# A change to a kernel

A Trainium2 kernel in raw Bass. Each change is traced through the code before it is run; then its result is given, and at the end why.

## The inputs

From the reference program:

~~~python
D_MODEL = 1024
BATCH = 1
SEQ = 512
DEPTH = 1
D_MIX = D_MODEL
MLSTM_WIDTH = D_MIX // 2
N_MLSTM_HEADS = 4
HEAD_DIM = MLSTM_WIDTH // N_MLSTM_HEADS
POOL_WIDTH = D_MIX - MLSTM_WIDTH
POOL_WINDOWS = (2, 4, 8, 16)
N_POOL_GROUPS = len(POOL_WINDOWS)
POOL_GROUP_DIM = POOL_WIDTH // N_POOL_GROUPS
CONV_WIDTH = 4
CHUNK = 64
D_FF = 2816
EPS = 1e-6
OFF_QK = 0
OFF_V = 2 * MLSTM_WIDTH
OFF_O = 3 * MLSTM_WIDTH
OFF_G = 4 * MLSTM_WIDTH
OFF_P = OFF_G + 2 * N_MLSTM_HEADS
D_IN_PROJ = OFF_P + POOL_WIDTH
kernel_name = "hymba_mlstm_pool_macaron"
_drawn_inputs = setup_inputs
def setup_inputs(seed: int = 0) -> dict:
    key = jax.random.key(seed)
    ks = jax.random.split(key, 24)
    nrm = lambda k, shape, scale: jax.random.normal(k, shape, jnp.float32) * scale
    gain = lambda k, shape: 1.0 + 0.1 * jax.random.normal(k, shape, jnp.float32)
    col_scale = jnp.ones((D_IN_PROJ,), jnp.float32).at[OFF_G:OFF_P].set(0.1)
    w_in = nrm(ks[5], (DEPTH, D_MODEL, D_IN_PROJ), D_MODEL ** -0.5) * col_scale
    b_i = nrm(ks[6], (DEPTH, N_MLSTM_HEADS), 0.1)
    b_f = jnp.linspace(3.0, 6.0, N_MLSTM_HEADS, dtype=jnp.float32)[None, :] + nrm(ks[7], (DEPTH, N_MLSTM_HEADS), 0.1)
    return {
        "x": nrm(ks[0], (BATCH, SEQ, D_MODEL), 1.0),
        "ffn1_norm": gain(ks[1], (DEPTH, D_MODEL)),
        "ffn1_w_gate": nrm(ks[2], (DEPTH, D_MODEL, D_FF), D_MODEL ** -0.5),
        "ffn1_w_up": nrm(ks[3], (DEPTH, D_MODEL, D_FF), D_MODEL ** -0.5),
        "ffn1_w_down": nrm(ks[4], (DEPTH, D_FF, D_MODEL), D_FF ** -0.5),
        "mix_norm": gain(ks[8], (DEPTH, D_MODEL)),
        "w_in": w_in,
        "b_gates": jnp.concatenate([b_i, b_f], axis=-1),
        "conv_w": nrm(ks[9], (DEPTH, CONV_WIDTH, 2 * MLSTM_WIDTH), CONV_WIDTH ** -0.5),
        "conv_b": nrm(ks[10], (DEPTH, 2 * MLSTM_WIDTH), 0.01),
        "mh_norm": gain(ks[11], (DEPTH, MLSTM_WIDTH)),
        "pool_w": nrm(ks[12], (DEPTH, N_POOL_GROUPS, POOL_GROUP_DIM, POOL_GROUP_DIM), POOL_GROUP_DIM ** -0.5),
        "pool_scale": gain(ks[13], (DEPTH, POOL_WIDTH)),
        "w_out": nrm(ks[14], (DEPTH, D_MIX, D_MODEL), D_MIX ** -0.5),
        "ffn2_norm": gain(ks[15], (DEPTH, D_MODEL)),
        "ffn2_w_gate": nrm(ks[16], (DEPTH, D_MODEL, D_FF), D_MODEL ** -0.5),
        "ffn2_w_up": nrm(ks[17], (DEPTH, D_MODEL, D_FF), D_MODEL ** -0.5),
        "ffn2_w_down": nrm(ks[18], (DEPTH, D_FF, D_MODEL), D_FF ** -0.5),
        "final_norm": gain(ks[19], (D_MODEL,)),
    }
def setup_inputs(seed=0):
    import zlib
    import numpy as np
    out = dict(_drawn_inputs(seed))
    spreads = {}
    factors = {'conv_b': 24.57}
    for name, (base, spread) in spreads.items():
        noise = np.random.default_rng([zlib.crc32(name.encode()), seed]).standard_normal(out[name].shape)
        drawn = base * np.exp(spread * noise) if base else spread * noise
        out[name] = __import__('jax').numpy.asarray(drawn.astype(out[name].dtype))
    for name, factor in factors.items():
        out[name] = (out[name] * factor).astype(out[name].dtype)
    return out
~~~

## The kernel

This version passes the check below. Parts that the changes do not touch are left out, as marked.

~~~python
from contextlib import ExitStack
import numpy as np
import concourse.bass as bass
from concourse import mybir
F32 = mybir.dt.float32
F32R = mybir.dt.float32r
I32 = mybir.dt.int32
ALU = mybir.AluOpType
ACT = mybir.ActivationFunctionType
P = 128
T = 512
D = 1024
KD = D // P
FF = 2816
FB = FF // P
HEADS = 4
TB = T // P
EPS = 1e-6
K_SCALE = float(P) ** -0.5
WINDOWS = (2, 4, 8, 16)
MAXWIN = 16
TINY = 1e-37
RSQRT_SEED = float(0x5F3759DF)
UNIT = 8 * P
SLOTS = 4
RAWS = 2
DN_UNITS = 3
UP1 = 0
DN1 = UP1 + 2 * FB
MIX = DN1 + DN_UNITS * KD
QK_UNIT = [MIX + i for i in (1, 2, 3, 4, 6, 7, 9, 10)]
V_UNIT = [MIX + i for i in (5, 8, 11, 12)]
O_UNIT = MIX + 13
PL_UNIT = O_UNIT + HEADS
WO_UNIT = PL_UNIT + HEADS
UP2 = WO_UNIT + KD
DN2 = UP2 + 2 * FB
N_UNITS = DN2 + DN_UNITS * KD
WARMUPS = 3
STEPS = 12
HSTEPS = STEPS + 3
V_GAIN = 0
V_CONVW = V_GAIN + 4 * KD
V_CONVB = V_CONVW + 4 * KD
V_MH = V_CONVB + KD
V_PSC = V_MH + HEADS
V_BG = V_PSC + HEADS
V_MEAN_D = V_BG + 1
V_MEAN_H = V_MEAN_D + 1
V_INV = V_MEAN_H + 1
N_VEC = V_INV + HEADS * MAXWIN
S_OFF = {0: 0, 1: 512, 3: 896, 2: 1024}
S_COLS = 1280
def build_layer(nc, weights, pool_w, x_t, vecs, consts, out):
    ctx = ExitStack()
    with ctx:
        def sb(name, shape, dt=F32):
            return ctx.enter_context(nc.sbuf_tensor(name, shape, dt))
        def sem(name):
            return ctx.enter_context(nc.semaphore(name))
# ... lines 61 to 68 left out
        QK, VB, SC, PO, PW, NM, SEL = 0, 8, 12, 15, 17, 18, 19
# ... lines 70 to 82 left out
        dcol = sb("dcol", [P, TB])
        cols = sb("cols", [P, 2 * TB * HEADS])
        emcol = sb("emcol", [P, TB * HEADS])
        em2 = sb("em2", [P, TB * HEADS])
        ps = ctx.enter_context(nc.psum_tensor("ps", [P, 8, T], F32))
        ccol, mcol = cols[:, 0:TB * HEADS], cols[:, TB * HEADS:]
        gs, us = (work[:, 0], work[:, 1]), (work[:, 2], work[:, 3])
        sq, ssq = (work[:, 2], work[:, 3]), work[:, 4]
# ... lines 91 to 100 left out
        p_lo = act_lo[:, SC:SC + 3].rearrange("p a n -> p (a n)")[:, 0:S_COLS]
        ps_sc = ps[:, 2:5].rearrange("p a n -> p (a n)")[:, 0:S_COLS]
        ps_num, ps_col, ps_rep = ps[:, 5], ps[:, 6], ps[:, 7]
        qk_bank = (1, 4, 3)
        v_bank = (5, 6, 7, 0)
        r_bank = (2, 7, 7, 7)
        def proj_bank(i):
            return (1 + i) % 2
# ... lines 109 to 121 left out
        qk_silu, qk_hi_made, qk_made = sem("qk_silu"), sem("qk_hi_made"), sem("qk_made")
        g_dve, g_act, cm_made, cols_made = sem("g_dve"), sem("g_act"), sem("cm_made"), sem("cols_made")
        v_hi_made, v_made = sem("v_hi_made"), sem("v_made")
        o_scaled, o_made = sem("o_scaled"), sem("o_made")
# ... lines 126 to 135 left out
        def scalar_of(col):
            return vec[:, col:col + 1]
        def f32(ap):
            return ap.bitcast(F32)
        @block.sync
        def _(sp):
            def load_x(d):
                sp.dma_start(x[:, d], x_t[d * P:(d + 1) * P]).then_inc(x_in[d], 16)
            def load(n, k):
                sp.dma_start(raw[:, k % RAWS], weights[bass.ds(n, 1)].rearrange("a p n -> p (a n)")
                             ).then_inc(raw_in[k % RAWS], 16)
# ... lines 147 to 168 left out
        def _(pe):
            def three_passes(acc, hi, lo, m_hi, m_lo, first, last):
                pe.matmul(acc, hi, m_hi, start=first, stop=False)
                pe.matmul(acc, hi, m_lo, start=False, stop=False)
                return pe.matmul(acc, lo, m_hi, start=False, stop=last)
            def weight(n, tile):
                s = n % SLOTS
                return w_hi[:, s, tile * P:(tile + 1) * P], w_lo[:, s, tile * P:(tile + 1) * P]
            def column_block(n, seen, acc, before=None, m_hi=xg_hi, m_lo=xg_lo):
                if seen is not None:
                    pe.wait_ge(lo_made, seen + 1)
                for k in range(KD):
                    if before is not None:
                        before(k)
                    mm = three_passes(acc, *weight(n, k), m_hi[:, k], m_lo[:, k], k == 0, k == KD - 1)
                mm.then_inc(unit_used, 1)
            def first_blocks(k):
                if k % 2 == 0:
                    pe.wait_ge(*((first_lo, k // 2 + 1) if k < 6 else (lo_made, 1)))
                pe.wait_ge(xg_made, k + 1)
            def mean_columns(stage):
                pe.wait_ge(ssq_made, KD * (stage + 1))
                for tb in range(TB):
                    mm = pe.matmul(ps_rep[:, tb:tb + 1], ssq[:, tb * P:(tb + 1) * P],
                                   scalar_of(V_MEAN_D), start=True, stop=True)
                mm.then_inc(ms_made, 1)
            def replicate(stage):
                pe.wait_ge(diag_made, stage + 1)
                pe.matmul(ps_rep, ones[:], diag, start=True, stop=True).then_inc(rep_made, 1)
            def ffn_up(base, p, stage):
                def step(f, j, first=False):
                    n = base + 2 * j
                    if not first or j >= 2:
                        pe.wait_ge(up_scaled, p * FB + f - 1)
                    if first and j == 0 and stage == 0:
                        column_block(n, None, ps[:, 0], first_blocks)
                    elif first and j == 0:
                        column_block(n, base, ps[:, 0], lambda k: pe.wait_ge(xg_made, KD * stage + k + 1))
                    elif first and j == 1:
                        column_block(n, base + 2, ps[:, 2], lambda k: mean_columns(stage) if k == 4 else None)
                    else:
                        column_block(n, f * 2 + base, ps[:, 2 * (j % 2)])
                    rep = (lambda k: replicate(stage) if k == 5 else None) if first and j == 1 else None
                    column_block(n + 1, f * 2 + (base + 1), ps[:, 2 * (j % 2) + 1], rep)
                step(0, 0, True)
                step(1, 1, True)
# ... lines 215 to 217 left out
            def ffn_down(base, p, out_stage):
                def step(d, j):
                    acc = ps[:, 4 + j % 2]
                    pe.wait_ge(ssq_made, d + (KD * (out_stage + 1) - 1))
                    for f in range(FB):
# ... lines 223 to 236 left out
            def mixer():
                def spread(h):
                    bank = ps[:, r_bank[h]]
                    if h == 1:
                        pe.wait_ge(v_made, TB)
                    elif h >= 2:
                        pe.wait_ge(r_copied, h)
                    if h == 3:
                        pe.wait_ge(hm_made, h - 2)
                    for part in neg_m:
                        mm = pe.matmul(bank, sel[:, h * P:(h + 1) * P], part, start=part is neg_m[0],
                                       stop=part is neg_m[1])
                    mm.then_inc(r_rep, 1)
                def scores(h):
                    if h == 0:
                        pe.wait_ge(cols_made, 2)
                        pe.wait_ge(r_copied, 1)
                        pe.wait_ge(u_made, 2 * HEADS)
# ... lines 255 to 265 left out
                def values(h):
# ... lines 267 to 277 left out
                    for tb in range(TB):
                        for S in range(tb + 1):
                            at = S_OFF[S] + (tb - S) * P
                            for part in (p_hi, p_lo):
                                mm = pe.matmul(ps_col[:, 2 * tb:2 * tb + 2], part[:, at:at + P], ones_r[:, :],
                                               start=(S == 0 and part is p_hi), stop=(S == tb and part is p_lo))
                    mm.then_inc(num_made, 1)
                def head_mean(h):
                    pe.wait_ge(sqn_made, h + 1)
                    pe.wait_ge(hcol_step, HSTEPS * h + 1)
                    for tb in range(TB):
                        mm = pe.matmul(ps_col[:, 8 + tb:9 + tb], sqn[:, tb * P:(tb + 1) * P],
                                       scalar_of(V_MEAN_H), start=True, stop=True)
                    mm.then_inc(ms_h, 1)
                def head_rep(h):
                    pe.wait_ge(hdiag_made, h + 1)
                    pe.wait_ge(r_copied, min(h + 3, HEADS))
                    pe.matmul(ps_rep, ones[:], diag, start=True, stop=True).then_inc(h_rep, 1)
                def proj(i, mean_of=None, rep_of=None):
                    n = O_UNIT + i
                    if i == 1:
                        pe.wait_ge(v_made, TB)
# ... lines 300 to 303 left out
                    def before(k):
                        if k == 4 and mean_of is not None:
                            head_mean(mean_of)
                        if k == 2 and rep_of is not None:
                            head_rep(rep_of)
                    column_block(n, n, ps[:, proj_bank(i)], before)
                def pool_mix(i):
                    g = HEADS - 1 - i
                    if i == 0:
                        pe.wait_ge(pw_made, 1)
                        pe.wait_ge(p_made, HEADS)
                    if i >= 2:
                        pe.wait_ge(pmx_made, i - 1)
                    pe.wait_ge(pool_made, i + 1)
                    at = slice(g * P, (g + 1) * P)
                    three_passes(ps[:, 2 + i % 2], act_hi[:, PW, at], act_lo[:, PW, at],
                                 act_hi[:, PO + i % 2], act_lo[:, PO + i % 2], True, True).then_inc(pm_made, 1)
                column_block(MIX, MIX, ps[:, 2], lambda k: pe.wait_ge(xg_made, KD + k + 1))
                mean_columns(1)
                for n in range(MIX + 1, O_UNIT):
                    if n in QK_UNIT:
                        i = QK_UNIT.index(n)
                        if i >= 3:
                            pe.wait_ge(u_made, i - 2)
                        column_block(n, n, ps[:, qk_bank[i % 3]])
                        if i == 0:
                            replicate(1)
                        continue
                    i = V_UNIT.index(n)
                    pe.wait_ge(lo_made, n + 1)
                    for kk in range(2):
# ... lines 335 to 337 left out
                        for tb in range(TB):
                            xh = xg_hi[:, k, tb * P:(tb + 1) * P]
                            xl = xg_lo[:, k, tb * P:(tb + 1) * P]
                            mm = three_passes(ps[:, v_bank[tb]], xh, xl, wh, wl, k == 0, k == KD - 1)
                    mm.then_inc(unit_used, 1)
                    if i == 2:
                        pe.wait_ge(cm_made, 1)
                        pe.wait_ge(u_made, 6)
                        for what in range(2):
                            rows = arena[0:HEADS, 1 if what == 0 else 3]
                            for tb in range(TB):
                                at = 4 * (4 * what + tb)
                                mm = pe.transpose(ps[:, 3, at:at + 4], rows[:, tb * P:(tb + 1) * P],
                                                  ident[0:HEADS, 0:HEADS])
                        mm.then_inc(cols_made, 1)
                        spread(0)
                scores(0)
                for h in range(HEADS):
                    proj(h, h - 1 if h else None)
                    if h + 1 < HEADS:
                        scores(h + 1)
# ... lines 359 to 371 left out
                def part(d, ks, first=False, last=False):
                    for k in ks:
                        if k >= HEADS:
                            pe.wait_ge(pmx_made, 2 * HEADS - k)
                        mm = three_passes(ps[:, 4 + d], *weight(WO_UNIT + d, k), act_hi[:, QK + k], act_lo[:, QK + k],
                                          first and k == ks[0], last and k == ks[-1])
                    if last:
                        mm.then_inc(unit_used, 1)
# ... lines 380 to 391 left out
                for d in range(2, KD):
                    n = WO_UNIT + d
                    if d >= 4:
                        pe.wait_ge(x_new, KD + d - 3)
                    column_block(n, n, ps[:, 4 + d % 4],
                                 m_hi=act_hi[:, QK:QK + KD], m_lo=act_lo[:, QK:QK + KD])
            pe.wait_ge(ones_made, 1)
# ... lines 399 to 410 left out
        def _(act):
            act.preload_act_table_set("silu_and_others")
            def split_hi(k, seen, loads, first=False):
                act.wait_ge(raw_in[k % RAWS], loads * 16)
                if not first:
                    act.wait_ge(unit_used, seen - (SLOTS - 1))
                act.activation(w_hi[:, k % SLOTS], raw[:, k % RAWS], ACT.Copy).then_inc(hi_made, 1)
            def prep_x(d, stage):
                if stage == 0:
                    act.wait_ge(x_in[d], 16)
                else:
                    act.wait_ge(x_new, KD * (stage - 1) + d + 1)
                if stage < 3:
                    act.activation(xg_hi[:, d], x[:, d], ACT.Copy, scale=scalar_of(V_GAIN + stage * KD + d)
                                   ).then_inc(xhi_made, 1)
            def square_x(d, stage):
                n = KD * stage + d
                if n >= 2:
                    act.wait_ge(ssq_made, n - 1)
                act.activation(sq[n % 2], x[:, d], ACT.Square).then_inc(sq_made, 1)
            def ffn_up(base, p):
                def step(f, j):
                    n = base + 2 * j
                    split_hi(n + SLOTS, f * 2 + (base + SLOTS), f + ((base + SLOTS) // 2 + 1))
                    act.wait_ge(gate_scaled, f + (p * FB + 1))
                    act.activation(gs[j % 2], gs[j % 2], ACT.Silu).then_inc(silu_made, 1)
                    split_hi(n + SLOTS + 1, f * 2 + (base + SLOTS + 1), f + ((base + SLOTS + 1) // 2 + 1))
                step(0, 0)
                step(1, 1)
                with act.Fori(1, FB // 2) as it:
                    step(it * 2, 2)
                    step(it * 2 + 1, 3)
            def out_blocks(base, per, stage):
                for d in range(KD):
                    for i in range(per):
                        n = base + per * d + SLOTS + i
                        if n < N_UNITS:
                            split_hi(n, n, n // RAWS + 1)
                    prep_x(d, stage)
                    square_x(d, stage)
            def mixer():
                nxt = [MIX + SLOTS]
                def split_next():
                    split_hi(nxt[0], nxt[0], nxt[0] // RAWS + 1)
                    nxt[0] += 1
                split_next()
                act.preload_act_table_set("natural_log_exp_and_others")
                fr = slice(32, 32 + HEADS)
                act.wait_ge(g_dve, 1)
                act.activation(arena[fr, 1], arena[fr, 0], ACT.Abs, bias=vec[fr, V_BG:V_BG + 1]).then_inc(g_act, 1)
                act.wait_ge(g_act, 1)
                act.activation(arena[fr, 1], arena[fr, 1], ACT.Exp, scale=-1.0).then_inc(g_act, 1)
                act.wait_ge(g_act, 2)
                act.activation(arena[fr, 1], arena[fr, 1], ACT.Ln, bias=ones[fr, 0:1]).then_inc(g_act, 1)
                def finish_qk(i):
                    h, is_k = i // 2, i % 2
                    act.wait_ge(conv_done, i + 1)
                    act.activation(work[:, 2 + i % 2], work[:, 2 + i % 2], ACT.Silu).then_inc(qk_silu, 1)
                    act.wait_ge(qk_silu, i + 1)
                    act.activation(act_hi[:, QK + h + HEADS * is_k], work[:, 2 + i % 2], ACT.Copy,
                                   scale=K_SCALE if is_k else 1.0).then_inc(qk_hi_made, 1)
                def copy_r(h):
                    act.wait_ge(r_rep, h + 1)
                    if h >= 2:
                        act.wait_ge(r_diag_made, h - 1)
                    act.activation(r_all[h % 2], ps[:, r_bank[h]], ACT.Copy).then_inc(r_copied, 1)
                pending = None
                for n in range(MIX + 1, O_UNIT - 1):
                    if n in QK_UNIT:
                        i = QK_UNIT.index(n)
                        act.wait_ge(u_made, i + 1)
                        if i >= 2:
                            act.wait_ge(qk_made, i - 1)
                        b = i // 2 + HEADS * (i % 2)
                        act.activation(work[:, 2 + i % 2], work[:, i % 2], ACT.Identity,
                                       bias=scalar_of(V_CONVB + b), scale=scalar_of(V_CONVW + 4 * b + 3)
                                       ).then_inc(conv0, 1)
                    else:
                        if n == V_UNIT[2]:
                            copy_r(0)
                        finish_qk(pending)
                        pending = None
                    split_next()
                    if pending is not None:
                        finish_qk(pending)
                    pending = i if n in QK_UNIT else None
                act.wait_ge(cols_made, 2)
                act.activation(emcol[:], mcol, ACT.Exp, scale=-1.0).then_inc(cols_made, 1)
                def gate(h):
                    act.wait_ge(o_scaled, h + 1)
                    act.activation(gate_of[h % 2], gate_of[h % 2], ACT.Sigmoid).then_inc(o_made, 1)
                def weights_of(h):
                    act.wait_ge(r_copied, h + 1)
                    if h == 0:
                        act.wait_ge(cols_made, 2)
                    else:
                        act.wait_ge(p_split, h)
                    for S in range(TB - 1):
                        act.activation(probs[:, S_OFF[S] + P:S_OFF[S] + T - S * P],
                                       r_all[h % 2][:, (S + 1) * P:T], ACT.Exp,
                                       bias=ccol[:, 4 * S + h:4 * S + h + 1])
                    act.wait_ge(r_diag_made, h + 1)
                    for S in range(TB):
                        ins = act.activation(probs[:, S_OFF[S]:S_OFF[S] + P], r_diag[:, S * P:(S + 1) * P],
                                             ACT.Exp, bias=ccol[:, 4 * S + h:4 * S + h + 1])
                    ins.then_inc(e_made, 1)
                def probs_hi(h):
                    act.wait_ge(p_made, h + 1)
                    if h >= 1:
                        act.wait_ge(num_made, h)
                    act.activation(p_hi, probs, ACT.Copy).then_inc(p_hi_made, 1)
                def square_num(h):
                    act.wait_ge(num_made, h + 1)
                    if h >= 1:
                        act.wait_ge(h_rep, h)
                    act.activation(sqn, ps_num, ACT.Square).then_inc(sqn_made, 1)
                def mixed_hi(h):
                    act.wait_ge(hm_made, h + 1)
                    act.activation(act_hi[:, QK + h], t1, ACT.Copy).then_inc(mix_hi_made, 1)
                def pool_hi(i):
                    act.wait_ge(pool_done, i + 1)
                    if i >= 2:
                        act.wait_ge(pm_made, i - 1)
                    act.activation(act_hi[:, PO + i % 2], pool_sums[i % 2][(HEADS - i) % 2], ACT.Copy).then_inc(pool_hi_made, 1)
                def pool_mixed_hi(i):
                    g = HEADS - 1 - i
                    act.wait_ge(pm_made, i + 1)
                    act.activation(act_hi[:, QK + HEADS + g], ps[:, 2 + i % 2], ACT.Copy,
                                   scale=scalar_of(V_PSC + g)).then_inc(pmx_hi, 1)
                weights_of(0)
                for tb in range(TB):
                    act.wait_ge(unit_used, V_UNIT[3] + 1)
                    act.activation(act_hi[:, VB + tb], ps[:, v_bank[tb]], ACT.Copy, scale=rcol[:, tb:tb + 1]
                                   ).then_inc(v_hi_made, 1)
                probs_hi(0)
                act.wait_ge(qk_made, 2 * HEADS)
                copy_r(1)
                split_next()
                act.wait_ge(pw_in, 16)
                act.activation(act_hi[:, PW], arena[:, 4], ACT.Copy).then_inc(pw_hi_made, 1)
                weights_of(1)
                for h in range(HEADS):
                    if h:
                        square_num(h - 1)
                        if h + 1 < HEADS:
                            copy_r(h + 1)
                        probs_hi(h)
                        if h + 1 < HEADS:
                            weights_of(h + 1)
                    gate(h)
                    split_next()
                    if h:
                        mixed_hi(h - 1)
                square_num(HEADS - 1)
                split_next()
                mixed_hi(HEADS - 1)
                split_next()
                pool_hi(0)
                split_next()
                pool_hi(1)
                pool_mixed_hi(0)
                pool_hi(2)
                split_next()
                pool_mixed_hi(1)
                pool_hi(3)
                pool_mixed_hi(2)
                pool_mixed_hi(3)
                assert nxt[0] == WO_UNIT + SLOTS
            for i in range(4):
                part = slice(2 * P * i, 2 * P * (i + 1))
                act.wait_ge(first_in[i] if i < 3 else raw_in[0], 16)
                act.activation(w_hi[:, 0, part], raw[:, 0, part], ACT.Copy).then_inc(first_hi if i < 3 else hi_made, 1)
                if i == 0:
                    act.wait_ge(vec_in, 16)
                prep_x(i, 0)
            for d in range(4, KD):
                if d == 6:
                    split_hi(1, 1, 1, True)
                prep_x(d, 0)
            square_x(0, 0)
            square_x(1, 0)
            split_hi(2, 2, 2, True)
            for d in range(2, KD):
                square_x(d, 0)
            split_hi(3, 3, 2, True)
            ffn_up(UP1, 0)
            out_blocks(DN1, DN_UNITS, 1)
            mixer()
            out_blocks(WO_UNIT, 1, 2)
            ffn_up(UP2, 1)
            out_blocks(DN2, DN_UNITS, 3)
        @block.gpsimd
        def _(pool):
            for i, t in enumerate((ident, ones, mask)):
                pool.dma_start(t[:], consts[i]).then_inc(const_in, 16)
            pool.dma_start(arena[:, 4], pool_w).then_inc(pw_in, 16)
            pool.wait_ge(const_in, 16 * 3)
            for h in range(HEADS):
                pool.wait_ge(r_copied, h + 1)
                if h == 0:
                    pool.wait_ge(cols_made, 1)
                else:
                    pool.wait_ge(e_made, h)
# ... lines 614 to 632 left out
        def _(dve):
            def split_lo(k, seen):
                dve.wait_ge(hi_made, seen + 1)
                dve.tensor_tensor(w_lo[:, k % SLOTS], raw[:, k % RAWS], f32(w_hi[:, k % SLOTS]),
                                  ALU.subtract).then_inc(lo_made, 1)
            def split_xg(d, stage):
                dve.wait_ge(xhi_made, KD * stage + d + 1)
                dve.scalar_tensor_tensor(xg_lo[:, d], x[:, d], scalar_of(V_GAIN + stage * KD + d),
                                         f32(xg_hi[:, d]), ALU.mult, ALU.subtract).then_inc(xg_made, 1)
            def add_square(d, stage):
                n = KD * stage + d
                dve.wait_ge(sq_made, n + 1)
                if d == 0:
                    dve.wait_ge(ssq_zero, stage + 1)
                else:
                    dve.wait_ge(ssq_made, n)
                dve.tensor_tensor(ssq, ssq, sq[n % 2], ALU.add).then_inc(ssq_made, 1)
            def clear_squares(stage):
                if stage:
                    dve.wait_ge(ms_made, stage)
                dve.memset(ssq, 0.0).then_inc(ssq_zero, 1)
            def rsqrt(step, count):
                def then(ins):
                    nonlocal count
                    ins.then_inc(step, 1)
                    count += 1
                    dve.wait_ge(step, count)
                then(dve.tensor_scalar(ycol[:].bitcast(I32), acol[:].bitcast(I32), 1, None, ALU.logical_shift_right))
                then(dve.tensor_scalar(ycol[:].bitcast(I32), ycol[:].bitcast(I32), -1.0, RSQRT_SEED, ALU.mult, ALU.add))
                for _ in range(3):
# ... lines 663 to 666 left out
            def make_diag(signal):
                for tb in range(TB):
                    ins = dve.tensor_scalar(diag[:, tb * P:(tb + 1) * P], ident[:], ycol[:, tb:tb + 1], None, ALU.mult)
                ins.then_inc(signal, 1)
            def inverse_rms(stage):
                base = STEPS * stage
                dve.wait_ge(ms_made, stage + 1)
                dve.tensor_scalar(acol[:], ps_rep[:, 0:TB], EPS, None, ALU.add).then_inc(col_step, 1)
                dve.wait_ge(col_step, base + 1)
                done = rsqrt(col_step, base + 1)
                assert done == base + STEPS
                if stage == 1:
                    dve.tensor_copy(rcol[:], ycol[:])
                make_diag(diag_made)
            def take_rinv(stage):
                dve.wait_ge(rep_made, stage + 1)
                dve.tensor_copy(rinv[:], ps_rep).then_inc(rinv_made, 1)
                dve.wait_ge(rinv_made, stage + 1)
            def ffn_up(base, p):
                def step(f, j):
                    n = base + 2 * j
                    g, u = gs[j % 2], us[j % 2]
                    G, U = ps[:, 2 * (j % 2)], ps[:, 2 * (j % 2) + 1]
# ... lines 690 to 699 left out
                    dve.wait_ge(prod_made, f + (p * FB + 1))
                    dve.tensor_scalar(hi, u, 1.0, None, ALU.mult).then_inc(act_hi_made, 1)
                    dve.wait_ge(act_hi_made, f + (p * FB + 1))
                    dve.tensor_tensor(lo, u, f32(hi), ALU.subtract).then_inc(act_made, 1)
# ... lines 704 to 708 left out
            def out_blocks(base, per, stage, factor, banks):
                for d in range(KD):
# ... lines 711 to 714 left out
                    dve.wait_ge(unit_used, n + per)
                    dve.scalar_tensor_tensor(x[:, d], ps[:, 4 + d % banks], factor, x[:, d],
                                             ALU.mult, ALU.add).then_inc(x_new, 1)
                    if n + SLOTS + per - 1 < N_UNITS:
# ... lines 719 to 723 left out
            def mixer():
                nxt = [MIX + SLOTS]
                def split_next():
                    split_lo(nxt[0], nxt[0])
                    nxt[0] += 1
                inverse_rms(1)
                take_rinv(1)
                R = slice(0, HEADS)
                fr = slice(32, 32 + HEADS)
                gsc, lf = arena[:, 0], arena[:, 2]
                def gates_in():
                    dve.tensor_tensor(arena[0:36, 0], ps[0:36, 2], rinv[0:36, :], ALU.mult).then_inc(g_dve, 1)
                    dve.wait_ge(g_dve, 1)
                    dve.tensor_scalar(lf[fr], gsc[fr], vec[fr, V_BG:V_BG + 1], 0.0, ALU.add, ALU.min).then_inc(g_dve, 1)
                    dve.tensor_scalar(gsc[R], gsc[R], vec[R, V_BG:V_BG + 1], None, ALU.add).then_inc(g_dve, 1)
                B, M, m = arena[R, 1], arena[R, 5], arena[R, 3]
                def gates_then(ins, count):
                    ins.then_inc(g_dve, 1)
                    dve.wait_ge(g_dve, count)
                def gates_first():
                    dve.wait_ge(g_dve, 3)
                    dve.wait_ge(g_act, 3)
                    gates_then(dve.tensor_tensor(lf[fr], lf[fr], arena[fr, 1], ALU.subtract), 4)
                    gates_then(dve.tensor_copy(lf[R], lf[fr]), 5)
                    gates_then(dve.tensor_tensor_scan(B, lf[R], lf[R], 0.0, ALU.add, ALU.min), 6)
                    gates_then(dve.tensor_tensor(B, gsc[R], B, ALU.subtract), 7)
                def gates_second():
                    gates_then(dve.tensor_tensor_scan(M, B, B, 0.0, ALU.max, ALU.max), 8)
                    gates_then(dve.tensor_scalar(neg_m[0], M, -1.0, None, ALU.mult), 9)
                    dve.scalar_tensor_tensor(neg_m[1], M, -1.0, f32(neg_m[0]), ALU.mult, ALU.subtract)
                    for h in range(HEADS):
                        dve.tensor_scalar(sel[:, h * P:(h + 1) * P], ones[R, :], ident[R, h:h + 1], None, ALU.mult)
                    dve.tensor_tensor_scan(m, lf[R], gsc[R], 0.0, ALU.add, ALU.max).then_inc(cm_made, 1)
                def taps(i):
                    b = i // 2 + HEADS * (i % 2)
                    u, a = work[:, i % 2], work[:, 2 + i % 2]
                    dve.wait_ge(u_made, i + 1)
                    dve.wait_ge(conv0, i + 1)
                    for back in range(1, 4):
                        ins = dve.scalar_tensor_tensor(a[:, back:T], u[:, 0:T - back],
                                                       scalar_of(V_CONVW + 4 * b + 3 - back), a[:, back:T],
                                                       ALU.mult, ALU.add)
                        if back < 3:
                            ins.then_inc(conv_step, 1)
                            dve.wait_ge(conv_step, 2 * i + back)
                    ins.then_inc(conv_done, 1)
                def qk_lo(i):
                    b = i // 2 + HEADS * (i % 2)
                    dve.wait_ge(qk_hi_made, i + 1)
                    dve.scalar_tensor_tensor(act_lo[:, QK + b], work[:, 2 + i % 2], K_SCALE if i % 2 else 1.0,
                                             f32(act_hi[:, QK + b]), ALU.mult, ALU.subtract).then_inc(qk_made, 1)
                gates_in()
                split_next()
                pending = None
                for n in range(MIX + 1, O_UNIT - 1):
                    if n in QK_UNIT:
                        i = QK_UNIT.index(n)
                        dve.wait_ge(unit_used, n + 1)
                        dve.tensor_tensor(work[:, i % 2], ps[:, qk_bank[i % 3]], rinv[:], ALU.mult).then_inc(u_made, 1)
                    if n == V_UNIT[2]:
                        dve.wait_ge(cols_made, 1)
                        dve.tensor_copy(cols[:], ps[:, 3, 0:2 * TB * HEADS]).then_inc(cols_made, 1)
                    if pending is not None:
                        taps(pending)
                    if n in QK_UNIT:
                        split_next()
                    if pending is not None:
                        qk_lo(pending)
                    if n in V_UNIT:
                        split_next()
                    pending = i if n in QK_UNIT else None
                    if n == V_UNIT[0]:
                        gates_first()
                    if n == V_UNIT[1]:
                        gates_second()
                dve.wait_ge(cols_made, 3)
                dve.scalar_tensor_tensor(em2[:], emcol[:], EPS, emcol[:], ALU.mult, ALU.mult).then_inc(cols_made, 1)
                def gate(h):
                    dve.wait_ge(unit_used, O_UNIT + h + 1)
                    dve.tensor_tensor(gate_of[h % 2], ps[:, proj_bank(h)], rinv[:], ALU.mult).then_inc(o_scaled, 1)
                def probs_of(h):
                    dve.wait_ge(sc_made, h + 1)
                    dve.wait_ge(e_made, h + 1)
                    dve.tensor_tensor(probs, probs, ps_sc, ALU.mult).then_inc(p_made, 1)
                def probs_lo(h):
                    dve.wait_ge(p_made, h + 1)
                    dve.wait_ge(p_hi_made, h + 1)
                    dve.tensor_tensor(p_lo, probs, f32(p_hi), ALU.subtract).then_inc(p_split, 1)
                def head_scale(h):
                    dve.wait_ge(num_made, h + 1)
                    count = HSTEPS * h
                    def then(ins):
                        nonlocal count
                        ins.then_inc(hcol_step, 1)
                        count += 1
                        dve.wait_ge(hcol_step, count)
                    then(dve.tensor_copy(qcol[:], ps_col[:, 0:8:2]))
                    then(dve.scalar_tensor_tensor(dcol[:], qcol[:], EPS, qcol[:], ALU.mult, ALU.mult))
                    if h == 0:
                        dve.wait_ge(cols_made, 4)
                    then(dve.tensor_tensor(dcol[:], dcol[:], em2[:, h:16:4], ALU.max))
                    dve.wait_ge(sqn_made, h + 1)
                    dve.wait_ge(o_made, h + 1)
                    if h >= 1:
                        dve.wait_ge(mix_made, h)
                    dve.scalar_tensor_tensor(t1, ps_num, scalar_of(V_MH + h), gate_of[h % 2],
                                             ALU.mult, ALU.mult).then_inc(t1_made, 1)
                def head_rsqrt(h):
                    count = HSTEPS * h + 3
                    dve.wait_ge(ms_h, h + 1)
                    dve.scalar_tensor_tensor(acol[:], ps_col[:, 8:8 + TB], TINY, dcol[:],
                                             ALU.add, ALU.add).then_inc(hcol_step, 1)
                    dve.wait_ge(hcol_step, count + 1)
                    rsqrt(hcol_step, count + 1)
                    make_diag(hdiag_made)
                def mixed(h):
                    dve.wait_ge(h_rep, h + 1)
                    dve.tensor_tensor(t1, t1, ps_rep, ALU.mult).then_inc(hm_made, 1)
                def mixed_lo(h):
                    dve.wait_ge(hm_made, h + 1)
                    dve.wait_ge(mix_hi_made, h + 1)
                    dve.tensor_tensor(act_lo[:, QK + h], t1, f32(act_hi[:, QK + h]),
                                      ALU.subtract).then_inc(mix_made, 1)
                def pool_in(i):
                    dve.wait_ge(unit_used, PL_UNIT + i + 1)
                    dve.tensor_tensor(pool_u[i % 2], ps[:, proj_bank(HEADS + i)], rinv[:], ALU.mult).then_inc(pu_made, 1)
                def pool_mean(i):
                    g = HEADS - 1 - i
                    u, s, dst = pool_u[i % 2], pool_sums[i % 2][g % 2], pool_sums[i % 2][(g + 1) % 2]
                    dve.wait_ge(win_step, sum(HEADS - k for k in range(i + 1)))
                    dve.wait_ge(pu_made, i + 1)
                    inv = vec[:, V_INV + MAXWIN * g:V_INV + MAXWIN * (g + 1)]
                    dve.tensor_tensor(dst[:, 0:MAXWIN], s[:, 0:MAXWIN], inv, ALU.mult).then_inc(pool_step, 1)
                    dve.scalar_tensor_tensor(dst[:, MAXWIN:T], s[:, MAXWIN:T], 1.0 / WINDOWS[g], u[:, MAXWIN:T],
                                             ALU.mult, ALU.subtract)
                    dve.wait_ge(pool_step, i + 1)
                    dve.tensor_tensor(dst[:, 0:MAXWIN], dst[:, 0:MAXWIN], u[:, 0:MAXWIN],
                                      ALU.subtract).then_inc(pool_done, 1)
                def pool_lo(i):
                    dve.wait_ge(pool_done, i + 1)
                    dve.wait_ge(pool_hi_made, i + 1)
                    dve.tensor_tensor(act_lo[:, PO + i % 2], pool_sums[i % 2][(HEADS - i) % 2],
                                      f32(act_hi[:, PO + i % 2]), ALU.subtract).then_inc(pool_made, 1)
                def pool_mixed_lo(i):
                    g = HEADS - 1 - i
                    dve.wait_ge(pmx_hi, i + 1)
                    dve.scalar_tensor_tensor(act_lo[:, QK + HEADS + g], ps[:, 2 + i % 2], scalar_of(V_PSC + g),
                                             f32(act_hi[:, QK + HEADS + g]), ALU.mult, ALU.subtract
                                             ).then_inc(pmx_made, 1)
                probs_of(0)
                for tb in range(TB):
                    dve.wait_ge(v_hi_made, tb + 1)
                    dve.scalar_tensor_tensor(act_lo[:, VB + tb], ps[:, v_bank[tb]], rcol[:, tb:tb + 1],
                                             f32(act_hi[:, VB + tb]), ALU.mult, ALU.subtract).then_inc(v_made, 1)
                probs_lo(0)
                split_next()
                dve.wait_ge(pw_hi_made, 1)
                dve.tensor_tensor(act_lo[:, PW], arena[:, 4], f32(act_hi[:, PW]), ALU.subtract).then_inc(pw_made, 1)
                for h in range(HEADS):
                    if h:
                        head_scale(h - 1)
                        probs_lo(h)
                        head_rsqrt(h - 1)
                    gate(h)
                    if h + 1 < HEADS:
                        probs_of(h + 1)
                    if h:
                        mixed(h - 1)
                    split_next()
                    if h:
                        mixed_lo(h - 1)
                head_scale(HEADS - 1)
                head_rsqrt(HEADS - 1)
                pool_in(0)
                split_next()
                mixed(HEADS - 1)
                mixed_lo(HEADS - 1)
                pool_in(1)
                split_next()
                pool_mean(0)
                pool_lo(0)
                pool_in(2)
                split_next()
                pool_mean(1)
                pool_lo(1)
                pool_mixed_lo(0)
                pool_mean(2)
                pool_lo(2)
                pool_in(3)
                split_next()
                pool_mixed_lo(1)
                pool_mean(3)
                pool_lo(3)
                pool_mixed_lo(2)
                pool_mixed_lo(3)
                clear_squares(2)
                assert nxt[0] == WO_UNIT + SLOTS
            dve.memset(diag, 0.0).then_inc(ones_made, 1)
            dve.memset(f32(ones_r[:]), 1.0)
            clear_squares(0)
            for i in range(4):
                part = slice(2 * P * i, 2 * P * (i + 1))
                dve.wait_ge(*((first_hi, i + 1) if i < 3 else (hi_made, 1)))
                dve.tensor_tensor(w_lo[:, 0, part], raw[:, 0, part], f32(w_hi[:, 0, part]),
                                  ALU.subtract).then_inc(first_lo if i < 3 else lo_made, 1)
                if i == 0:
                    dve.wait_ge(vec_in, 16)
                split_xg(i, 0)
            for d in range(4, KD):
                split_xg(d, 0)
                if d == 6:
                    split_lo(1, 1)
            dve.wait_ge(const_in, 16 * 3)
            add_square(0, 0)
            add_square(1, 0)
# ... lines 939 to 959 left out
def _blocks(w):
    rows, cols = w.shape
    return w.reshape(rows // P, P, cols // P, P).transpose(2, 1, 0, 3).reshape(cols // P, P, rows)
def kernel(**inputs):
    import concourse.bacc as bacc
    from concourse.bass_utils import run_bass_kernel_spmd
    a = {k: np.asarray(v) for k, v in inputs.items()}
    def ffn(p):
        gate, up = _blocks(a[p + "_w_gate"][0]), _blocks(a[p + "_w_up"][0])
        yield np.stack([gate, up], 1).reshape(2 * FB, P, UNIT)
        down = np.zeros((KD, P, DN_UNITS, UNIT), np.float32)
        down.reshape(KD, P, DN_UNITS * UNIT)[:, :, :FF] = _blocks(a[p + "_w_down"][0])
        yield down.transpose(0, 2, 1, 3).reshape(DN_UNITS * KD, P, UNIT)
    def mixer():
# ... lines 974 to 981 left out
        v = w[:, 2 * half:3 * half].reshape(4, 2, P, half).transpose(0, 2, 1, 3).reshape(4, P, UNIT)
        place = {n: qk[i] for i, n in enumerate(QK_UNIT)} | {n: v[i] for i, n in enumerate(V_UNIT)}
        yield np.stack([place[n] for n in sorted(place)])
        yield _blocks(w[:, 3 * half:4 * half])
# ... lines 986 to 990 left out
    def columns(at, v):
        vecs[:, at:at + v.size // P] = v.reshape(-1, P).T
# ... lines 993 to 1001 left out
    for g, win in enumerate(WINDOWS):
        at = V_INV + MAXWIN * g
        vecs[:, at:at + MAXWIN] = (1.0 / np.minimum(np.arange(1, MAXWIN + 1), win)).astype(np.float32)
    causal = np.arange(P)[:, None] <= np.arange(P)[None, :]
    consts = np.stack([np.eye(P), np.ones((P, P)), np.where(causal, 0.0, -1e30)]).astype(np.float32)
    arrays = {"weights": weights, "pool_w": pool_w, "x_t": a["x"][0].T, "vecs": vecs, "consts": consts}
    arrays = {k: np.ascontiguousarray(v) for k, v in arrays.items()}
    nc = bacc.Bacc("TRN2", target_bir_lowering=False, num_devices=1)
    args = [nc.dram_tensor(k, v.shape, F32, kind="ExternalInput").ap() for k, v in arrays.items()]
    out = nc.dram_tensor("out", (D, T), F32, kind="ExternalOutput").ap()
# ... lines 1012 to 1015 left out
~~~

## The check

Each version is built for the chip and then run in the instruction-level simulator with its race detector on. The run must end, and the outputs must be finite and agree with the reference within bounds. A version can fail by a data race, a semaphore race, a deadlock, NaN or inf, wrong values, a read of memory that it has not written, or a refusal by the build. The simulator fills memory that was never written with NaN and refuses most reads of bytes that still belong to an earlier tile.

## Change 1, to the kernel above

~~~diff
--- before.py
+++ after.py
@@ -475,7 +475,7 @@
                         act.wait_ge(r_diag_made, h - 1)
                     act.activation(r_all[h % 2], ps[:, r_bank[h]], ACT.Copy).then_inc(r_copied, 1)
                 pending = None
-                for n in range(MIX + 1, O_UNIT - 1):
+                for n in range(MIX + 1, V_UNIT[2]):
                     if n in QK_UNIT:
                         i = QK_UNIT.index(n)
                         act.wait_ge(u_made, i + 1)
@@ -486,14 +486,14 @@
                                        bias=scalar_of(V_CONVB + b), scale=scalar_of(V_CONVW + 4 * b + 3)
                                        ).then_inc(conv0, 1)
                     else:
-                        if n == V_UNIT[2]:
-                            copy_r(0)
                         finish_qk(pending)
                         pending = None
                     split_next()
                     if pending is not None:
                         finish_qk(pending)
                     pending = i if n in QK_UNIT else None
+                copy_r(0)
+                finish_qk(pending)
                 act.wait_ge(cols_made, 2)
                 act.activation(emcol[:], mcol, ACT.Exp, scale=-1.0).then_inc(cols_made, 1)
                 def gate(h):
@@ -546,6 +546,7 @@
                 act.wait_ge(qk_made, 2 * HEADS)
                 copy_r(1)
                 split_next()
+                split_next()
                 act.wait_ge(pw_in, 16)
                 act.activation(act_hi[:, PW], arena[:, 4], ACT.Copy).then_inc(pw_hi_made, 1)
                 weights_of(1)
@@ -557,9 +558,11 @@
                         probs_hi(h)
                         if h + 1 < HEADS:
                             weights_of(h + 1)
+                        if h == 1:
+                            split_next()
                     gate(h)
-                    split_next()
                     if h:
+                        split_next()
                         mixed_hi(h - 1)
                 square_num(HEADS - 1)
                 split_next()
@@ -775,27 +778,28 @@
                 gates_in()
                 split_next()
                 pending = None
-                for n in range(MIX + 1, O_UNIT - 1):
+                for n in range(MIX + 1, V_UNIT[2]):
                     if n in QK_UNIT:
                         i = QK_UNIT.index(n)
                         dve.wait_ge(unit_used, n + 1)
                         dve.tensor_tensor(work[:, i % 2], ps[:, qk_bank[i % 3]], rinv[:], ALU.mult).then_inc(u_made, 1)
-                    if n == V_UNIT[2]:
-                        dve.wait_ge(cols_made, 1)
-                        dve.tensor_copy(cols[:], ps[:, 3, 0:2 * TB * HEADS]).then_inc(cols_made, 1)
                     if pending is not None:
                         taps(pending)
-                    if n in QK_UNIT:
+                    if n < QK_UNIT[7]:
                         split_next()
-                    if pending is not None:
-                        qk_lo(pending)
-                    if n in V_UNIT:
-                        split_next()
+                        if pending is not None:
+                            qk_lo(pending)
                     pending = i if n in QK_UNIT else None
                     if n == V_UNIT[0]:
                         gates_first()
                     if n == V_UNIT[1]:
                         gates_second()
+                dve.wait_ge(cols_made, 1)
+                dve.tensor_copy(cols[:], ps[:, 3, 0:2 * TB * HEADS]).then_inc(cols_made, 1)
+                taps(7)
+                qk_lo(6)
+                split_next()
+                qk_lo(7)
                 dve.wait_ge(cols_made, 3)
                 dve.scalar_tensor_tensor(em2[:], emcol[:], EPS, emcol[:], ALU.mult, ALU.mult).then_inc(cols_made, 1)
                 def gate(h):
@@ -877,11 +881,14 @@
                                              f32(act_hi[:, VB + tb]), ALU.mult, ALU.subtract).then_inc(v_made, 1)
                 probs_lo(0)
                 split_next()
+                split_next()
                 dve.wait_ge(pw_hi_made, 1)
                 dve.tensor_tensor(act_lo[:, PW], arena[:, 4], f32(act_hi[:, PW]), ALU.subtract).then_inc(pw_made, 1)
                 for h in range(HEADS):
                     if h:
                         head_scale(h - 1)
+                        if h == 1:
+                            split_next()
                         probs_lo(h)
                         head_rsqrt(h - 1)
                     gate(h)
@@ -889,8 +896,7 @@
                         probs_of(h + 1)
                     if h:
                         mixed(h - 1)
-                    split_next()
-                    if h:
+                        split_next()
                         mixed_lo(h - 1)
                 head_scale(HEADS - 1)
                 head_rsqrt(HEADS - 1)
~~~

### Trace

1. Hunks, in order.
 - ACT loop bound: `range(MIX + 1, O_UNIT - 1)` becomes `range(MIX + 1, V_UNIT[2])`. With MIX = 68, V_UNIT = 73, 76, 79, 80 and O_UNIT = 81, n runs 69..78 instead of 69..79.
 - ACT: `copy_r(0)` and `finish_qk(pending)` move after the loop (bank 2, r_all, work[3], qk_silu, qk_hi_made); the split that went with n = 79 leaves.
 - ACT: a second `split_next()` follows `copy_r(1)` (w_hi, raw, hi_made).
 - ACT head loop: the h = 0 split leaves; at h = 1 one is added after `weights_of(h + 1)`.
 - DVE loop: the same bound; the split now stands before `qk_lo`, with neither at n = 78; the tail copies cols, then runs taps(7), qk_lo(6), a split and qk_lo(7).
 - DVE: a second split after `probs_lo(0)`.
 - DVE head loop: the h = 0 split leaves; at h = 1 one is added between `head_scale(h - 1)` and `probs_lo(h)`.

2. Do the split numbers still agree?
 - ACT: 72 before the loop, 73..82 in it, 83 and 84 after `copy_r(1)`. Then h = 1 takes 85 and 86, h = 2 takes 87, h = 3 takes 88, and the tail takes 89..92.
 - DVE: 72 after gates_in, 73..81 for n = 69..77, 82 in the tail, 83 and 84 after `probs_lo(0)`. Then 85 and 86 at h = 1, 87, 88, and 89..92.
 - Both end at 93 = WO_UNIT + SLOTS, so the asserts hold.

3. First and middle trips of the projection loop.
 - At n = 69, i = 0, DVE writes u and splits 73. At n = 70 it writes u(1), runs taps(0), splits 74 and runs qk_lo(0).
 - At n = 73 the order is now taps(3), split 77, qk_lo(3). The split needs hi_made 78. ACT there runs finish_qk(3), which needs conv_done 4 from the taps already issued, then split 77, which needs unit_used 74.
 - PE's unit 73 needs lo_made 74, given at n = 69, and nothing from qk_lo(3). No cycle forms.
 - ACT at n = 77, i = 6 needs qk_made 5; qk_lo(4) ran at n = 75. ACT at n = 78 needs qk_made 6; qk_lo(5) ran at n = 76.

4. Last trip and tail. Could waiting for cols earlier block DVE?
 - `dve.wait_ge(cols_made, 1)` needs PE to finish unit 79 (lo_made 80, given at n = 75), cm_made 1 (gates_second at n = 76) and u_made 6. All are available.
 - ACT at n = 78 splits 82 (unit_used 79), then finish_qk(6) needs conv_done 7 from taps(6), issued before the cols wait. `copy_r(0)` needs r_rep 1 from spread(0), which follows the transposes.
 - DVE then passes taps(7), qk_lo(6) on qk_hi_made 7, split 82 on hi_made 83, and qk_lo(7) after ACT's finish_qk(7). This closes.
 - work[2] and work[3] stay ordered: silu waits for conv_done, and qk_lo waits for qk_hi_made. No later Identity writes them here.
 - `cols_made` still counts PE 1, DVE 2, ACT 3, DVE 4, each raised after the previous one.

5. Is unit 83 split too late?
 - ACT splits 83 only after `copy_r(1)`, which needs r_rep 2. Unit 83 is proj(2), and PE issues scores(2) before proj(2).
 - Part of `scores` and the call of spread(1) are left out, so their exact place is not claimed. Unit 82, for proj(1), is ready from step 4.
 - The data path has scores(2) overwrite ps_sc, which `probs_of(1)` reads after e_made 2, and that needs r_copied 2. So r_rep 2 is needed before proj(2) in any case. Nothing printed contradicts this; the place remains only partly visible.

6. Head loop at h = 0. ACT runs gate(0) on o_scaled 1. DVE runs gate(0) on unit_used 82 and then probs_of(1) on sc_made 2 and e_made 2; ACT's `weights_of(1)` supplies the latter after p_split 1 from `probs_lo(0)`. Both engines have split through 84, so hi_made stands at 85.

7. Head loop at h = 1: does the added split pair up?
 - DVE order: `head_scale(0)`; `split_next()`, that is `split_lo(85, 85)` with `dve.wait_ge(hi_made, seen + 1)`, hi_made ≥ 86; then `probs_lo(1)`, which raises p_split to 2.
 - ACT order: `square_num(0)`; `copy_r(2)`; `probs_hi(1)`; `weights_of(2)`; then `split_next()`, which is split_hi(85) and raises hi_made to 86.
 - Inside `weights_of(2)` stands `act.wait_ge(p_split, h)` with h = 2. p_split is raised only by `probs_lo`: 1 from probs_lo(0), 2 from probs_lo(1).
 - Thus ACT waits for p_split 2 before it can raise hi_made to 86, while DVE waits for hi_made 86 before it can issue probs_lo(1).

8. Can another source break this?
 - The printed increments of hi_made are `split_hi` and the startup's last part for unit 0, one per unit, so 85 after unit 84.
 - The Trainium skill's page on PSUM gives the ScalarE and VectorE queues as strict FIFO, so neither engine can pass its blocked wait to reach the later instruction.
 - In the earlier order DVE's split 85 stood at h = 0 and ACT's stood after gate(0), both before this p_split wait, so the cycle is new.

9. Does head_scale(0) itself hold? It needs num_made 1, cols_made 4, sqn_made 1 (square_num(0), before ACT's block) and o_made 1. `values` is partly left out, but a stall here would also be a hang.

10. Remaining places. Splits 86..88 at h = 1..3 lie after gate(h) on both engines and pair in order, though they are not reached. Operands and banks are unchanged and no new access lacks its wait, so no race or wrong value comes before step 7. The forecast is a two-engine cycle between hi_made and p_split, certain on every schedule.

Verdict before the run: it deadlocks (chance of passing: 2 in 100).

### Result

The version deadlocked.

~~~text
DeadlockException: Deadlock detected!
simulate(): machine quiescent with 13 timeline(s) still parked — deadlock:
  Core 0: DVE waits for ACT, ACT waits for DVE.
  The program has branches, so an instruction said to be still to come may never run.
  Core 0: DVE is stuck at I-3587 (TensorTensor, kernel.py:639): hi_made (Sem119) is 85 and must be >= 86. ACT I-2717 (Activation, kernel.py:417) would add 1, but comes 8 instructions after I-2707, where ACT is stuck; 43 more instructions would add to it.
  Core 0: ACT is stuck at I-2707 (Activation, kernel.py:509): p_split (Sem161) is 1 and must be >= 2. DVE I-3590 (TensorTensor, kernel.py:815) would add 1, but comes 2 instructions a
~~~

## Trying a fix

Step 7 found this: DVE holds at hi_made 85, needing 86, and ACT at p_split 1, needing 2, because weights_of(2) precedes ACT's split 85. The message is cut in ACT's last sentence. Splitting after probs_hi(1) supplies hi_made before that wait and keeps DVE's intended order; later pairs are already aligned.

~~~diff
--- before.py
+++ after.py
@@ -557,8 +557,8 @@
                             copy_r(h + 1)
                         probs_hi(h)
+                        if h == 1:
+                            split_next()
                         if h + 1 < HEADS:
                             weights_of(h + 1)
-                        if h == 1:
-                            split_next()
                     gate(h)
                     if h:
~~~

Split 85 on ACT needs unit_used 82, which proj(0) supplies before the scores that probs_hi(1) already depends on. It then raises hi_made to 86, DVE splits and runs probs_lo(1), and p_split 2 releases weights_of(2). Split numbers and totals stay equal. The remaining risk is a wait in the left-out PE, SP or Pool lines, or a lost indirect ordering that the deadlock hid. Chance of passing: 87 in 100.

The patched version passed the check.

The run confirms that the build and the check accept the kernel with ACT's split 85 ahead of `weights_of(2)`; the patched version was not run on a chip. The patch cures the fault and adds no wait. It gives up the place the change chose for ACT's half, so the `Exp` work of `weights_of(2)` now follows that copy. Moving DVE's added `split_next()` below `probs_lo(h)` is another place to mend, not tried.

## Why change 1 failed

Two in-order engines deadlock when each must pass a wait before it can issue the increment that the other waits for. The order of the lines in each engine's block shows this. Before the change, both halves of the split of unit 85 stood ahead of the `p_split` wait.

A chip would hang too (not run): the two semaphore waits come from the code, and the Trainium skill's PSUM page gives the ScalarE and VectorE queues as strict FIFO.

The trace in hindsight. The forecast was right. Step 7 decided it by setting both engines' h = 1 orders side by side, and step 8 excluded another source of `hi_made`; both hold.

Steps 5 and 9 left doubts over `scores` and `values`, which are partly left out. The result settles them as far as the stall: `hi_made` at 85 shows that ACT had split units 83 and 84, and DVE was parked at the split that follows `head_scale(0)`. The later splits of step 10 were not reached in the failing run; the patched version keeps them and passed.

To carry over. When a paired produce and consume step is moved on two in-order engines, list every wait that now stands before the producing half, and check that none needs, directly or through another engine, a signal that the consuming engine issues only after its own half. A wait before the consuming half may need a signal that the producer issues after its half, as long as nothing between them needs the consumer's half.
